# A change to a kernel

A Trainium2 kernel in Tile for eight cores. Each change is traced through the code before it is run; then its result is given, and at the end why.

## The inputs

From the reference program:

~~~python
D_MODEL = 1024
BATCH = 1
SEQ = 512
DEPTH = 1
D_CONV = 1024
CONV_K = 31
D_RNN = 1280
LRU_HEADS = 16
LRU_BLOCK = D_RNN // LRU_HEADS
LRU_CONV_K = 4
LRU_C = 8.0
D_FF = ((int(math.ceil(8 * D_MODEL / 3)) + 255) // 256) * 256
IN_SPLITS = (2 * D_CONV, D_RNN, D_RNN, D_MODEL, D_MODEL)
D_IN = sum(IN_SPLITS)
EPS = 1e-6
kernel_name = "hybrid_conformer_conv_rglru_gated_block"
_drawn_inputs = setup_float32
def setup_float32(seed: int = 0) -> dict:
    key = jax.random.key(0)
    ks = jax.random.split(key, 32)
    f32 = jnp.float32
    L = DEPTH
    def nrm(k, shape, fan_in, scale=1.0):
        return jax.random.normal(k, shape, f32) * (scale * fan_in ** -0.5)
    def small(k, shape, s=0.02):
        return jax.random.normal(k, shape, f32) * s
    x = jax.random.normal(ks[0], (BATCH, SEQ, D_MODEL), f32)
    a0 = jax.random.uniform(ks[16], (L, D_RNN), f32, 0.9, 0.999)
    lru_lambda = jnp.log(a0) - jnp.log1p(-a0)
    return {
        "x": x,
        "norm1_g": 1.0 + small(ks[1], (L, D_MODEL)),
        "w_in": nrm(ks[2], (L, D_MODEL, D_IN), D_MODEL),
        "b_in": small(ks[3], (L, D_IN)),
        "conv_dw_w": nrm(ks[4], (L, CONV_K, D_CONV), CONV_K),
        "conv_dw_b": small(ks[5], (L, D_CONV)),
        "conv_ln_g": 1.0 + small(ks[6], (L, D_CONV)),
        "conv_ln_b": small(ks[7], (L, D_CONV)),
        "conv_w_out": nrm(ks[8], (L, D_CONV, D_MODEL), D_CONV),
        "conv_b_out": small(ks[9], (L, D_MODEL)),
        "lru_conv_w": nrm(ks[10], (L, LRU_CONV_K, D_RNN), LRU_CONV_K),
        "lru_conv_b": small(ks[11], (L, D_RNN)),
        "lru_wa": nrm(ks[12], (L, LRU_HEADS, LRU_BLOCK, LRU_BLOCK), LRU_BLOCK),
        "lru_ba": small(ks[13], (L, D_RNN)),
        "lru_wx": nrm(ks[14], (L, LRU_HEADS, LRU_BLOCK, LRU_BLOCK), LRU_BLOCK),
        "lru_bx": small(ks[15], (L, D_RNN)),
        "lru_lambda": lru_lambda,
        "lru_w_out": nrm(ks[17], (L, D_RNN, D_MODEL), D_RNN),
        "w_mix_out": nrm(ks[18], (L, D_MODEL, D_MODEL), D_MODEL),
        "norm2_g": 1.0 + small(ks[19], (L, D_MODEL)),
        "ffn_w1": nrm(ks[20], (L, D_MODEL, D_FF), D_MODEL),
        "ffn_w3": nrm(ks[21], (L, D_MODEL, D_FF), D_MODEL),
        "ffn_w2": nrm(ks[22], (L, D_FF, D_MODEL), D_FF),
        "norm_f_g": 1.0 + small(ks[23], (D_MODEL,)),
    }
def setup_float32(seed=0):
    import zlib
    import numpy as np
    out = dict(_drawn_inputs(seed))
    spreads = {}
    factors = {'norm1_g': 5.179,
     'b_in': 2.971,
     'conv_dw_b': 16.362,
     'conv_ln_g': 40.078,
     'conv_ln_b': 42.212,
     'conv_b_out': 30.379,
     'lru_conv_b': 11.073,
     'lru_ba': 41.321,
     'lru_bx': 35.742,
     'norm2_g': 16.303,
     'norm_f_g': 24.489}
    for name, (base, spread) in spreads.items():
        noise = np.random.default_rng([zlib.crc32(name.encode()), seed]).standard_normal(out[name].shape)
        drawn = base * np.exp(spread * noise) if base else spread * noise
        out[name] = __import__('jax').numpy.asarray(drawn.astype(out[name].dtype))
    for name, factor in factors.items():
        out[name] = (out[name] * factor).astype(out[name].dtype)
    return out
def setup_inputs():
    return {k: jnp.asarray(v).astype(jnp.bfloat16) for k, v in setup_float32(0).items()}
~~~

## The kernel

This version passes the check below.

~~~python
from concourse import bass, mybir
from concourse.masks import make_identity
AF = mybir.ActivationFunctionType
ALU = mybir.AluOpType
E = mybir.EngineType
BF = mybir.dt.bfloat16
F32 = mybir.dt.float32
EIGHT = ("core_a", "core_b", "hbm")
GROUPS = [list(range(8))]
EPS = 1e-6
def input_shard_spec():
    return {
        "conv_dw_w": (None, None, EIGHT),
        "conv_dw_b": (None, EIGHT),
        "lru_conv_w": (None, None, EIGHT),
        "lru_conv_b": (None, EIGHT),
        "lru_wa": (None, EIGHT, None, None),
        "lru_wx": (None, EIGHT, None, None),
        "lru_ba": (None, EIGHT),
        "lru_bx": (None, EIGHT),
        "lru_lambda": (None, EIGHT),
        "ffn_w1": (None, None, EIGHT),
        "ffn_w3": (None, None, EIGHT),
        "ffn_w2": (None, EIGHT, None),
    }
def bc(ap, dim, n):
    a = ap.unsqueeze(dim)
    shape = list(a.shape)
    shape[dim] = n
    return a.broadcast_to(shape)
def kernel(tc, ins, outs):
    nc = tc.nc
    out = outs[0]
    from contextlib import ExitStack
    with ExitStack() as es:
        es.enter_context(nc.allow_low_precision("bf16 activations"))
        es.enter_context(nc.allow_non_contiguous_dma("weight slices"))
        es.enter_context(tc.manual_schedule(engines={E.PE, E.Activation, E.DVE, E.Pool, E.SP}))
        P = es.enter_context(tc.sbuf_pool(name="sb", bufs=1))
        PS = es.enter_context(tc.psum_pool(name="ps", bufs=8))
        reuse = dict(hs="junk0", gel0="junk1", gel1="thg", snd_h0="s8a", snd_h1="s8b",
                     xc="x0", xg="a_sb", xn="T0", un="T1", mb="hT4", squ="u2", sqx="hT6",
                     s1_0="x0", s1_1="x1", s1_2="x2", s3_0="hT0", s3_1="hT1", s3_2="hT2", sl_0="hT3", sl_1="hT4",
                     sl_2="s8a", fT0="a_sb", fT1="u2", fT2="s8b", snd_f0="T0", snd_f1="T1", snd_f2="A0", snd_f3="A1",
                     snd_o0="hT5", snd_o1="hT6", snd_o2="hT0", snd_o3="hT1", jo0="A20", jo1="A21", jo2="hT2", jo3="hT3", th00="x0", th01="x1", th10="x2", th11="x3", tha="y0",
                     snd_g="y1", mw2="hold", mw4="junk0", mw6="y0", w1_1="ma1",  IX0="th00", IX1="th10", mult0="y0m", mult1="y1m", w1_0="w_gab")
        def sb(shape, dt, name):
            return P.tile(shape, dt, name=name, tag=reuse.get(name, name))
        def ps(shape=(128, 512), dt=F32):
            return PS.tile(list(shape), dt, name="ps", tag="ps")
        def mm(o, l, r, start, stop, **kw):
            nc.tensor.matmul(o, lhsT=l, rhs=r, start=start, stop=stop, skip_group_check=True, **kw)
        rcv_g = sb([128, 8, 2, 64], BF, "rcv_g")
        rcv_h = sb([128, 8, 64], BF, "rcv_h")
        rcv_t = sb([128, 2, 64], BF, "rcv_t")
        rcv_u = sb([128, 8, 64], BF, "rcv_u")
        rcv_x = [sb([128, 8, 2, 64], BF, f"rcv_x{i}") for i in range(4)]
        rcv_r = sb([128, 8, 64], F32, "rcv_r")
        NJ = 4
        rcv_f = [sb([128, 1024], BF, f"rcv_f{j}") for j in range(NJ)]
        rcv_o = [sb([128, 1024], BF, f"rcv_o{j}") for j in range(NJ)]
        shared = [rcv_g, rcv_h, rcv_t, rcv_u, *rcv_x, rcv_r, *rcv_f, *rcv_o]
        cc = es.enter_context(
            tc.collective(replica_groups=GROUPS, shared_outs=[t[:] for t in shared], sems=len(shared))
        )
        nsem = [0]
        def a2a(dst, src):
            s = cc.sems[nsem[0]]
            nsem[0] += 1
            inc = cc.remote_dma_broadcast_einops(dst, src, remote_sem=s, rearrange="R p S f -> S p R f")
            cc.wait_inc(s, inc, acquire=[dst])
        def ag(dst, src):
            s = cc.sems[nsem[0]]
            nsem[0] += 1
            inc = cc.remote_dma_broadcast_einops(dst, src, remote_sem=s, repeat="R p f -> S p R f")
            cc.wait_inc(s, inc, acquire=[dst])
        wz = sb([128, 512], BF, "wz")
        nc.vector.memset(wz[:], 0.0)
        pw = ps()
        for i in range(9):
            mm(pw[:], wz[:, 0:128], wz[:], True, True)
        r1 = sb([8, 128], BF, "r1")
        rA = sb([14, 80], BF, "rA")
        rB = sb([6, 80], BF, "rB")
        rC = sb([34, 128], BF, "rC")
        rD = sb([26, 128], BF, "rD")
        x_sb = [sb([128, 1024], BF, f"x{i}") for i in range(4)]
        for i in range(4):
            (nc.sync if i % 2 == 0 else nc.scalar).dma_start(out=x_sb[i][:], in_=ins["x"][0, i * 128:(i + 1) * 128, :])
            if i == 0:
                nc.sync.dma_start(out=r1[:], in_=ins["norm1_g"][0].rearrange("(k p) -> k p", p=128))
        pid = nc.sync.partition_id()
        b_in = ins["b_in"]
        epst = sb([128, 1], F32, "epst")
        nc.gpsimd.memset(epst[:], EPS)
        hold = sb([128, 1], F32, "hold")
        nc.gpsimd.memset(hold[:], 0.0)
        ident = sb([128, 128], BF, "ident")
        make_identity(nc, ident[:])
        U = sb([128, 4, 540], BF, "U")
        nc.gpsimd.memset(U[:, :, 0:32], 0.0)
        zp = [sb([80, 515], BF, f"zp{h}") for h in range(2)]
        for h in range(2):
            nc.gpsimd.memset(zp[h][:, 0:3], 0.0)
        W4 = sb([128, 4, 8], F32, "W4")
        nc.gpsimd.memset(W4[:], 0.0)
        for o, n in ((4, "lru_lambda"), (0, "lru_ba"), (2, "lru_bx")):
            nc.gpsimd.dma_start(out=rB[o:o + 2, :], in_=ins[n][0].rearrange("(h p) -> h p", p=80))
        wab = [sb([80, 2, 80], BF, n) for n in ("lwa", "lwx")]
        w_in = ins["w_in"][0].rearrange("(k p) c -> p k c", p=128)
        def win(off, per, name, pieces):
            t = sb([128, 8, per], BF, name)
            n = 8 // pieces
            for i in range(pieces):
                nc.sync.dma_start(out=t[:, i * n:(i + 1) * n, :],
                                  in_=w_in[:, i * n:(i + 1) * n, bass.ds(pid * per + off, per)])
            return t
        w_rx = win(2048, 160, "w_rx", 2)
        for j, c in ((0, 2048), (2, 3328)):
            nc.sync.dma_start(out=rA[j:j + 2, :],
                              in_=b_in[0, bass.ds(pid * 160 + c, 160)].rearrange("(h p) -> h p", p=80))
        w_a = win(0, 128, "w_a", 2)
        for j, c in ((32, 0), (33, 1024)):
            nc.sync.dma_start(out=rC[j:j + 1, :], in_=b_in[:, bass.ds(pid * 128 + c, 128)])
        w_g = win(1024, 128, "w_g", 2)
        w_rg = win(3328, 160, "w_rg", 2)
        nc.sync.dma_start(out=rD[0:2, :], in_=b_in[0, bass.ds(pid * 256 + 4608, 256)].rearrange("(b p) -> b p", p=128))
        w_gab = win(4608, 256, "w_gab", 2)
        x_own = sb([64, 1024], BF, "x_own")
        nc.sync.dma_start(out=x_own[:], in_=ins["x"][0, bass.ds(pid * 64, 64), :])
        lw = sb([128, 10, 1024], BF, "lw")
        lwv = ins["lru_w_out"][0].rearrange("(r p) c -> p r c", p=160)
        for i in range(4):
            nc.sync.dma_start(out=lw[:, 2 * i:2 * i + 2, :], in_=lwv[0:128, 2 * i:2 * i + 2, :])
        lwt = ins["lru_w_out"][0].rearrange("(r p) c -> r p c", p=160)
        for i in range(2):
            nc.sync.dma_start(out=lw[:, 8 + i, :], in_=lwt[:, 128 + 16 * i:144 + 16 * i, :])
        bout = sb([1, 1024], BF, "bout")
        nc.sync.dma_start(out=bout[:], in_=ins["conv_b_out"][:, :])
        cw = sb([128, 8, 1024], BF, "cw")
        cwv = ins["conv_w_out"][0].rearrange("(k p) c -> p k c", p=128)
        for i in range(4):
            nc.sync.dma_start(out=cw[:, i * 2:(i + 1) * 2, :], in_=cwv[:, i * 2:(i + 1) * 2, :])
        mwv = ins["w_mix_out"][0].rearrange("(k p) c -> p k c", p=128)
        mwk = [None] * 8
        def load_mix(k, n):
            t = sb([128, n, 1024], BF, f"mw{k}")
            nc.sync.dma_start(out=t[:], in_=mwv[:, k:k + n, :])
            for i in range(n):
                mwk[k + i] = t[:, i, :]
        warm = sb([128, 1], F32, "warm")
        nc.scalar.activation(out=warm[:], in_=epst[:], func=AF.Sqrt)
        ones = sb([128, 128], BF, "ones")
        nc.vector.memset(ones[:], 1.0)
        quad = sb([128, 128], F32, "quad")
        sdel = sb([128, 32], BF, "sdel")
        nc.vector.tensor_tensor(out=sdel[:], in0=ident[:, 0:32], in1=ident[:, 32:64], op=ALU.add)
        for j in (2, 3):
            nc.vector.tensor_tensor(out=sdel[:], in0=sdel[:], in1=ident[:, j * 32:(j + 1) * 32], op=ALU.add)
        sel = sb([128, 32], BF, "sel")
        nc.vector.memset(sel[:, 16:32], 0.0)
        nc.vector.tensor_tensor(out=sel[:, 0:16], in0=sdel[:, 0:16], in1=sdel[:, 16:32], op=ALU.add)
        for q in range(4):
            nc.vector.tensor_copy(out=quad[:, q * 32:(q + 1) * 32], in_=sdel[:])
        def turn(rows, n, w, name):
            t = ps((w, n), BF)
            nc.tensor.transpose(t[:], rows[:], ident[:n, :n])
            c = sb([w, n], F32, name)
            nc.vector.tensor_copy(out=c[:], in_=t[:])
            return c
        ss = [sb([128, 1], F32, f"ss{i}") for i in range(4)]
        rs = [sb([128, 1], F32, f"rs{i}") for i in range(4)]
        dg = [sb([128, 128], BF, f"dg{i}") for i in range(4)]
        junk = [sb([128, 1024], BF, f"junk{i}") for i in range(2)]
        def sq_act(i):
            nc.scalar.activation(out=junk[0][:], in_=x_sb[i][:], func=AF.Square, accum_out=ss[i][:])
        def sq_dve(i):
            nc.vector.scalar_tensor_tensor(out=junk[1][:], in0=x_sb[i][:], scalar=1.0, in1=x_sb[i][:],
                                           op0=ALU.mult, op1=ALU.mult, accum_out=ss[i][:])
        def rsq(i):
            nc.scalar.activation(out=ss[i][:], in_=ss[i][:], func=AF.Sqrt, scale=1.0 / 1024, bias=epst[:])
        def dgs(i):
            nc.vector.reciprocal(out=rs[i][:], in_=ss[i][:])
            nc.vector.tensor_scalar(out=dg[i][:], in0=ident[:], scalar1=rs[i][:], scalar2=None, op0=ALU.mult)
        hTp = [sb([128, 2, 512], BF, f"hT{2 * i}") for i in range(4)]
        hT = [hTp[k // 2][:, k % 2, :] for k in range(8)]
        def turn_x(half):
            tk = [ps() for _ in range(4)]
            for i in range(2):
                for k in range(8):
                    c = k % 2 * 256 + i * 128
                    mm(tk[k // 2][:, c:c + 128], x_sb[half * 2 + i][:, k * 128:(k + 1) * 128],
                       dg[half * 2 + i][:], i == 0 and k % 2 == 0, True)
            return tk
        def evac_x(half, i, tk, ks=(0, 1)):
            o = hTp[i][:, :, half * 256:half * 256 + 256]
            t = tk[i][:].rearrange("p (k t) -> p k t", k=2)
            if i % 2 == 0:
                for k in ks:
                    nc.scalar.activation(out=o[:, k, :], in_=t[:, k, :], func=AF.Copy, scale=g1[:, 2 * i + k:2 * i + k + 1])
            else:
                nc.vector.tensor_tensor(out=o, in0=t, in1=bc(g1[:, 2 * i:2 * i + 2], 2, 256), op=ALU.mult)
        def proj(w, c0, m, t=None, ks=range(8), ts=slice(0, 512)):
            t = ps() if t is None else t
            for k in ks:
                mm(t[:m, 0:ts.stop - ts.start], w[:, k, c0:c0 + m], hT[k][:, ts], k == 0, k == 7)
            return t
        tr1 = ps((128, 8), BF)
        nc.tensor.transpose(tr1[:], r1[:], ident[:8, :8])
        sq_act(0)
        rsq(0)
        sq_dve(1)
        rsq(1)
        dgs(0)
        nc.gpsimd.dma_start(out=rA[4:12, :], in_=ins["lru_conv_w"][0].rearrange("k (h p) -> (k h) p", p=80))
        sq_act(2)
        g1 = sb([128, 8], F32, "g1")
        nc.vector.tensor_copy(out=g1[:], in_=tr1[:])
        dgs(1)
        nc.gpsimd.dma_start(out=rA[12:14, :], in_=ins["lru_conv_b"][0].rearrange("(h p) -> h p", p=80))
        tkA = turn_x(0)
        rsq(2)
        sq_dve(3)
        evac_x(0, 0, tkA, (0,))
        rsq(3)
        evac_x(0, 0, tkA, (1,))
        dgs(2)
        dgs(3)
        nc.gpsimd.dma_start(out=rC[0:31, :], in_=ins["conv_dw_w"][0])
        nc.gpsimd.dma_start(out=rC[31:32, :], in_=ins["conv_dw_b"][:, :])
        for t, n in zip(wab, ("lru_wa", "lru_wx")):
            nc.gpsimd.dma_start(out=t[:], in_=ins[n][0].rearrange("h i j -> i h j"))
        for i in range(1, 4):
            evac_x(0, i, tkA)
        tkB = turn_x(1)
        for i in range(4):
            evac_x(1, i, tkB)
        cA = turn(rA, 14, 80, "cA")
        d4 = sb([80, 8, 80], BF, "d4")
        nc.gpsimd.tensor_tensor(out=d4[:], in0=bc(ident[:80, :80], 1, 8), in1=bc(cA[:, 4:12], 2, 80), op=ALU.mult)
        for o, n in ((2, "conv_ln_g"), (10, "conv_ln_b"), (18, "norm2_g")):
            nc.gpsimd.dma_start(out=rD[o:o + 8, :], in_=ins[n][0].rearrange("(k p) -> k p", p=128))
        half = (slice(0, 256), slice(256, 512))
        trx = [[ps(), ps()], None]
        for k in range(8):
            for h in range(2):
                proj(w_rx, h * 80, 80, trx[0][h], (k,), half[0])
        cB = turn(rB, 6, 80, "cB")
        trx[1] = [ps(), ps()]
        for k in range(8):
            for h in range(2):
                proj(w_rx, h * 80, 80, trx[1][h], (k,), half[1])
        hb = sb([80, 4], F32, "hb")
        nc.vector.tensor_scalar(out=hb[:], in0=cB[:, 0:4], scalar1=0.5, scalar2=None, op0=ALU.mult)
        sp4 = sb([80, 2], F32, "sp4")
        nc.scalar.activation(out=sp4[:], in_=cB[:, 4:6], func=AF.Softplus, scale=-1.0)
        nc.scalar.activation(out=warm[:], in_=epst[:], func=AF.Tanh)
        xb = [sb([80, 512], BF, f"xb{h}") for h in range(2)]
        for h in range(2):
            nc.vector.tensor_scalar(out=zp[h][:, 3:259], in0=trx[0][h][:80, 0:256],
                                    scalar1=cA[:, h:h + 1], scalar2=None, op0=ALU.add)
        nc.scalar.activation(out=zp[0][:, 259:515], in_=trx[1][0][:80, 0:256], func=AF.Identity, bias=cA[:, 0:1])
        nc.vector.tensor_scalar(out=zp[1][:, 259:515], in0=trx[1][1][:80, 0:256], scalar1=cA[:, 1:2], scalar2=None,
                                op0=ALU.add)
        ta = proj(w_a, 0, 128)
        cC = turn(rC, 34, 128, "cC")
        a_sb = sb([128, 512], BF, "a_sb")
        nc.scalar.activation(out=a_sb[:], in_=ta[:], func=AF.Identity, bias=cC[:, 32:33])
        nc.vector.tensor_scalar(out=sp4[:], in0=sp4[:], scalar1=4.0, scalar2=None, op0=ALU.mult)
        hbg = sb([128, 1], F32, "hbg")
        nc.vector.tensor_scalar(out=hbg[:], in0=cC[:, 33:34], scalar1=0.5, scalar2=None, op0=ALU.mult)
        for q in range(2):
            for h in range(2):
                t = ps()
                for k in range(4):
                    mm(t[:80, 0:256], d4[:, 2 * k + h, :], zp[h][:, k + q * 256:k + q * 256 + 256], k == 0, k == 3)
                nc.vector.tensor_scalar(out=xb[h][:, q * 256:q * 256 + 256], in0=t[:80, 0:256],
                                        scalar1=cA[:, 12 + h:13 + h], scalar2=None, op0=ALU.add)
        for g in range(4):
            for j in range(4):
                n = 8 if j < 3 else 7
                src = cC[32 * g:32 * (g + 1), (2 - j) % 4:31:4]
                nc.gpsimd.tensor_scalar(out=W4[32 * j:32 * (j + 1), g, 8 - n:8], in0=src[:, 0:n],
                                        scalar1=0.5, scalar2=None, op0=ALU.mult)
        cL = sb([128, 4, 8, 32], BF, "cL")
        nc.gpsimd.tensor_tensor(
            out=cL[:].rearrange("p g i c -> p (g i) c"),
            in0=bc(sdel[:], 1, 32),
            in1=bc(W4[:].rearrange("p g i -> p (g i)"), 2, 32),
            op=ALU.mult,
        )
        th = [[sb([80, 512], F32, f"th{h}{gi}") for gi in range(2)] for h in range(2)]
        y = [sb([80, 512], F32, f"y{h}") for h in range(2)]
        T = [sb([80, 512], F32, f"T{h}") for h in range(2)]
        A = [sb([80, 512], F32, f"A{h}") for h in range(2)]
        A2 = [sb([80, 512], F32, f"A2{h}") for h in range(2)]
        V = T
        IX = [sb([80, 512], BF, f"IX{h}") for h in range(2)]
        def gates(h):
            for gi in range(2):
                t = ps()
                mm(t[:80, :], wab[gi][:, h, :], xb[h][:], True, True)
                nc.scalar.activation(out=th[h][gi][:], in_=t[:80, :], func=AF.Tanh, scale=0.5,
                                     bias=hb[:, 2 * gi + h:2 * gi + h + 1])
        def decay(h):
            nc.scalar.activation(out=T[h][:], in_=y[h][:], func=AF.Tanh)
            nc.scalar.activation(out=A2[h][:], in_=y[h][:], func=AF.Exp, scale=-2.0)
            nc.scalar.activation(out=A[h][:], in_=y[h][:], func=AF.Exp, scale=-1.0)
        def y_of(h):
            nc.vector.tensor_scalar(out=y[h][:], in0=th[h][0][:], scalar1=1.0, scalar2=sp4[:, h:h + 1], op0=ALU.add,
                                    op1=ALU.mult)
        def ix_of(h):
            nc.vector.scalar_tensor_tensor(out=IX[h][:], in0=th[h][1][:], scalar=1.0, in1=xb[h][:], op0=ALU.add,
                                           op1=ALU.mult)
        def v_of(h):
            nc.vector.scalar_tensor_tensor(out=V[h][:], in0=A2[h][:], scalar=1.0, in1=T[h][:], op0=ALU.add,
                                           op1=ALU.mult)
        tg = proj(w_g, 0, 128, None, range(0, 4))
        gates(0)
        gates(1)
        y_of(0)
        ix_of(0)
        y_of(1)
        proj(w_g, 0, 128, tg, range(4, 8))
        thg = sb([128, 512], BF, "thg")
        nc.scalar.activation(out=thg[:], in_=tg[:], func=AF.Tanh, scale=0.5, bias=hbg[:])
        u2 = sb([128, 512], BF, "u2")
        nc.vector.scalar_tensor_tensor(out=u2[:], in0=thg[:], scalar=1.0, in1=a_sb[:], op0=ALU.add, op1=ALU.mult)
        decay(0)
        decay(1)
        trg = [proj(w_rg, 0, 80), proj(w_rg, 80, 80)]
        for g in range(4):
            for j in range(4):
                o = U[32 * j:32 * (j + 1), g, 28 + j:540]
                i_ = u2[32 * g:32 * (g + 1), 0:512 - j]
                (nc.gpsimd if j == 3 else nc.vector).tensor_copy(out=o, in_=i_)
        ix_of(1)
        mu_ = [sb([80, 512], BF, f"mult{h}") for h in range(2)]
        hs = sb([80, 2, 512], BF, "hs")
        for h in range(2):
            v_of(h)
            nc.scalar.activation(out=mu_[h][:], in_=V[h][:], func=AF.Sqrt, scale=0.25)
        for h in range(2):
            nc.vector.tensor_tensor(out=IX[h][:], in0=IX[h][:], in1=mu_[h][:], op=ALU.mult)
            nc.vector.tensor_tensor_scan(out=hs[:, h, :], data0=A[h][:], data1=IX[h][:], initial=0.0,
                                         op0=ALU.mult, op1=ALU.add)
        cD = turn(rD, 26, 128, "cD")
        hbd = sb([128, 2], F32, "hbd")
        nc.vector.tensor_scalar(out=hbd[:], in0=cD[:, 0:2], scalar1=0.5, scalar2=None, op0=ALU.mult)
        tcv = ps()
        for i in range(8):
            for g in range(4):
                mm(tcv[32 * g:32 * (g + 1), :], cL[:, g, i, :], U[:, g, 4 * i:4 * i + 512], i == 0, i == 7,
                   tile_position=(0, 32 * g))
        snd_u = sb([128, 512], BF, "snd_u")
        nc.scalar.activation(out=snd_u[:], in_=tcv[:], func=AF.Identity, bias=cC[:, 31:32])
        a2a(rcv_u[:], snd_u[:].rearrange("p (s t) -> p s t", s=8))
        nc.scalar.copy(out=warm[:], in_=hold[:])
        load_mix(0, 2)
        load_mix(2, 2)
        squ = sb([128, 8, 64], BF, "squ")
        nc.gpsimd.tensor_tensor(out=squ[:], in0=rcv_u[:], in1=rcv_u[:], op=ALU.mult)
        for h in range(2):
            gel = sb([80, 512], BF, f"gel{h}")
            nc.scalar.activation(out=gel[:], in_=trg[h][:80, :], func=AF.Gelu_apprx_tanh, bias=cA[:, 2 + h:3 + h])
            snd_h = sb([80, 512], BF, f"snd_h{h}")
            nc.vector.tensor_tensor(out=snd_h[:], in0=hs[:, h, :], in1=gel[:], op=ALU.mult)
            sv = snd_h[:].rearrange("p (s t) -> p s t", s=8)
            if h == 0:
                a2a(rcv_h[0:80], sv)
            else:
                s = cc.sems[nsem[0]]
                nsem[0] += 1
                inc = cc.remote_dma_broadcast_einops(rcv_h[80:128], sv[0:48], remote_sem=s,
                                                     rearrange="R p S f -> S p R f")
                for i in range(2):
                    inc += cc.remote_dma_broadcast_einops(rcv_t[:, i, :], sv[48 + 16 * i:64 + 16 * i], remote_sem=s,
                                                          rearrange="R p S f -> S (R p) f")
                cc.wait_inc(s, inc, acquire=[rcv_h[80:128], rcv_t[:]])
        load_mix(4, 2)
        f2 = lambda t: t[:].rearrange("p s h t -> p s (h t)")
        snd_g = sb([128, 8, 2, 64], BF, "snd_g")
        tha = sb([128, 2, 512], BF, "tha")
        def gate_mm(gi, t=None):
            t = proj(w_gab, gi * 128, 128) if t is None else t
            nc.scalar.activation(out=tha[:, gi, :], in_=t[:], func=AF.Tanh, scale=0.5, bias=hbd[:, gi:gi + 1])
        def gate_fin(gi):
            nc.vector.tensor_scalar(out=snd_g[:, :, gi, :], in0=tha[:, gi, :].rearrange("p (s t) -> p s t", s=8),
                                    scalar1=0.5, scalar2=0.5, op0=ALU.mult, op1=ALU.add)
        gate_mm(0)
        gate_fin(0)
        gate = rcv_g[:].rearrange("p r b t -> p (r b) t")
        tgb = proj(w_gab, 128, 128, None, range(0, 2))
        ps_mu = ps()
        for r in range(8):
            mm(ps_mu[:, 0:64], ones[:], rcv_u[:, r, :], r == 0, r == 7)
        proj(w_gab, 128, 128, tgb, range(2, 4))
        ps_sq = ps()
        for r in range(8):
            mm(ps_sq[:, 0:64], ones[:], squ[:, r, :], r == 0, r == 7)
        proj(w_gab, 128, 128, tgb, range(4, 8))
        ps_b = ps()
        def lru_out():
            for r in range(10):
                rhs = rcv_h[:, r, :] if r < 8 else rcv_t[:, r - 8, :]
                for c in range(8):
                    mm(ps_b[:, c * 64:(c + 1) * 64], lw[:, r, c * 128:(c + 1) * 128], rhs, r == 0 and c == 0, r == 9)
        mu = sb([128, 64], F32, "mu")
        nc.vector.tensor_scalar(out=mu[:], in0=ps_mu[:, 0:64], scalar1=1.0 / 1024, scalar2=None, op0=ALU.mult)
        var = sb([128, 64], F32, "var")
        mu2 = sb([128, 64], F32, "mu2")
        nc.vector.tensor_tensor(out=mu2[:], in0=mu[:], in1=mu[:], op=ALU.mult)
        xc = sb([128, 8, 64], BF, "xc")
        nc.vector.tensor_tensor(out=xc[:], in0=rcv_u[:], in1=bc(mu[:], 1, 8), op=ALU.subtract)
        nc.vector.scalar_tensor_tensor(out=var[:], in0=ps_sq[:, 0:64], scalar=1.0 / 1024, in1=mu2[:], op0=ALU.mult,
                                       op1=ALU.subtract)
        nc.vector.tensor_scalar(out=var[:], in0=var[:], scalar1=0.0, scalar2=EPS, op0=ALU.max, op1=ALU.add)
        nc.scalar.activation(out=var[:], in_=var[:], func=AF.Sqrt)
        nc.scalar.activation(out=warm[:], in_=epst[:], func=AF.Silu)
        rv = sb([128, 64], F32, "rv")
        nc.vector.reciprocal(out=rv[:], in_=var[:])
        xg = sb([128, 8, 64], BF, "xg")
        nc.vector.tensor_tensor(out=xg[:], in0=xc[:], in1=bc(cD[:, 2:10], 2, 64), op=ALU.mult)
        gate_mm(1, tgb)
        xn = sb([128, 8, 64], BF, "xn")
        un = sb([128, 8, 64], BF, "un")
        for q in range(2):
            k4 = slice(4 * q, 4 * q + 4)
            nc.vector.tensor_tensor(out=xn[:, k4, :], in0=xg[:, k4, :], in1=bc(rv[:], 1, 4), op=ALU.mult)
            if q == 0:
                gate_fin(1)
                a2a(f2(rcv_g), f2(snd_g))
            nc.vector.tensor_tensor(out=xn[:, k4, :], in0=xn[:, k4, :], in1=bc(cD[:, 10 + 4 * q:14 + 4 * q], 2, 64),
                                    op=ALU.add)
            nc.scalar.activation(out=un[:, k4, :], in_=xn[:, k4, :], func=AF.Silu)
        FT = ((0, 128), (128, 128), (256, 96))
        w1k, w3k = [], []
        def load_up(i, which):
            lst, n, nm = ((w1k, "ffn_w1", "w1"), (w3k, "ffn_w3", "w3"))[which]
            v = ins[n][0].rearrange("(k p) c -> p k c", p=128)
            t = sb([128, 4, 352], BF, f"{nm}_{i}")
            nc.sync.dma_start(out=t[:], in_=v[:, i * 4:(i + 1) * 4, :])
            lst += [t[:, k, :] for k in range(4)]
        load_up(0, 0)
        load_mix(6, 2)
        load_up(0, 1)
        v3 = lambda t: t[:].rearrange("p (c t) -> p c t", c=8)
        lru_out()
        mb = sb([128, 8, 64], BF, "mb")
        nc.vector.tensor_tensor(out=mb[:], in0=v3(ps_b), in1=gate[:, 8:16, :], op=ALU.mult)
        ps_x = [ps() for _ in range(4)]
        for c in range(8):
            mm(ps_x[c // 2][:, c % 2 * 64:c % 2 * 64 + 64], x_own[:, c * 128:(c + 1) * 128], ident[:64, :64], c % 2 == 0,
               False)
        ps_a = [ps(), ps()]
        for c in range(8):
            mm(ps_a[c // 4][:, c % 4 * 64:c % 4 * 64 + 64], bout[:, c * 128:(c + 1) * 128], ones[0:1, 0:64], c % 4 == 0,
               False)
        for ks, hf in (((0, 1, 2, 3), (0, 1)), ((4, 5, 6, 7), (0,)), ((4, 5, 6, 7), (1,))):
            for k in ks:
                for h in hf:
                    for c in range(4 * h, 4 * h + 4):
                        mm(ps_a[h][:, c % 4 * 64:c % 4 * 64 + 64], cw[:, k, c * 128:(c + 1) * 128], un[:, k, :], False, k == 7)
        ma = [sb([128, 4, 64], BF, f"ma{h}") for h in range(2)]
        for h in range(2):
            k4 = slice(4 * h, 4 * h + 4)
            nc.vector.tensor_tensor(out=ma[h][:], in0=ps_a[h][:, 0:256].rearrange("p (c t) -> p c t", c=4),
                                    in1=gate[:, k4, :], op=ALU.mult)
            nc.vector.tensor_tensor(out=ma[h][:], in0=ma[h][:], in1=mb[:, k4, :], op=ALU.add)
        snd_x = [sb([128, 2, 64], BF, f"snd_x{i}") for i in range(4)]
        sqx = sb([128, 8, 64], BF, "sqx")
        def mix(i, ks):
            for c in range(2):
                for k in ks:
                    mm(ps_x[i][:, c * 64:(c + 1) * 64], mwk[k][:, (2 * i + c) * 128:(2 * i + c + 1) * 128],
                       ma[k // 4][:, k % 4, :], False, k == 7)
        mix(0, range(0, 4))
        mix(1, range(0, 4))
        for i in range(4):
            mix(i, range(4 if i < 2 else 0, 8))
            xq = ps_x[i][:, 0:128].rearrange("p (c t) -> p c t", c=2)
            nc.vector.tensor_tensor(out=snd_x[i][:], in0=xq, in1=bc(cD[:, 18 + 2 * i:20 + 2 * i], 2, 64), op=ALU.mult)
            ag(rcv_x[i][:].rearrange("p r c t -> p r (c t)"), snd_x[i][:].rearrange("p c t -> p (c t)"))
            nc.scalar.activation(out=sqx[:, 2 * i:2 * i + 2, :], in_=xq, func=AF.Square)
        load_up(1, 0)
        load_up(1, 1)
        w2 = [sb([n, 1024], BF, f"w2_{i}") for i, (o, n) in enumerate(FT)]
        for t, (o, n) in zip(w2, FT):
            nc.sync.dma_start(out=t[:], in_=ins["ffn_w2"][0, o:o + n, :])
        gF = sb([128, 256], BF, "gF")
        for q in range(4):
            nc.sync.dma_start(
                out=gF[q * 32:(q + 1) * 32, :],
                in_=bc(ins["norm_f_g"][q * 256:(q + 1) * 256], 0, 32),
            )
        x2r = sb([128, 8, 80], BF, "x2r")
        nc.gpsimd.memset(x2r[:, :, 64:80], 0.0)
        ps_v = ps()
        up = [[ps(), ps()] for _ in FT]
        def ffn_up(fi, cs):
            o, n = FT[fi]
            for w, t in zip((w1k, w3k), up[fi]):
                for c in cs:
                    mm(t[:n, :].rearrange("p (r t) -> p r t", r=8), w[c][:, o:o + n], rcv_x[c // 2][:, :, c % 2, :],
                       c == 0, c == 7)
        ffn_up(0, (0, 1))
        for r in range(8):
            mm(ps_v[:, 0:64], ones[:], sqx[:, r, :], r == 0, r == 7)
        rstd = sb([128, 64], F32, "rstd")
        nc.scalar.activation(out=rstd[:], in_=ps_v[:, 0:64], func=AF.Sqrt, scale=1.0 / 1024, bias=epst[:])
        nc.vector.reciprocal(out=rstd[:], in_=rstd[:])
        ag(rcv_r[:], rstd[:])
        for i in range(4):
            nc.scalar.copy(out=x2r[:, 2 * i:2 * i + 2, 0:64], in_=ps_x[i][:, 0:128].rearrange("p (c t) -> p c t", c=2))
        nc.scalar.activation(out=warm[:], in_=epst[:], func=AF.Silu)
        rB_ = rcv_r[:].rearrange("p r t -> p (r t)")
        ffn_up(0, (2, 3))
        for fi in (1, 2):
            ffn_up(fi, (0, 1, 2, 3))
        fT = []
        for fi, (o, n) in enumerate(FT):
            ffn_up(fi, range(4, 8))
            s1 = sb([n, 512], F32, f"s1_{fi}")
            s3 = sb([n, 512], BF, f"s3_{fi}")
            f = sb([n, 512], BF, f"fT{fi}")
            nc.vector.tensor_tensor(out=s1[:], in0=up[fi][0][:n, :], in1=rB_[:n, :], op=ALU.mult)
            sl = sb([n, 512], BF, f"sl_{fi}")
            nc.scalar.activation(out=sl[:], in_=s1[:], func=AF.Silu)
            nc.vector.tensor_tensor(out=s3[:], in0=up[fi][1][:n, :], in1=rB_[:n, :], op=ALU.mult)
            sjt = lambda t: t[:].rearrange("k (s j t) -> k j s t", s=8, j=NJ)
            nc.vector.tensor_tensor(out=f[:].rearrange("k (j s t) -> k j s t", s=8, j=NJ), in0=sjt(sl), in1=sjt(s3),
                                    op=ALU.mult)
            fT.append(f)
        nc.scalar.activation(out=warm[:], in_=epst[:], func=AF.Sqrt)
        down = {}
        CHUNKS = {j: ((0, 512), (512, 1024)) for j in range(NJ - 1)}
        CHUNKS[NJ - 1] = ((0, 512), (512, 768), (768, 1024))
        def ffn_down(j, fis, cs=None):
            if j not in down:
                down[j] = [ps() for _ in CHUNKS[j]]
            for fi in fis:
                w = fT[fi][:, j * 128:(j + 1) * 128]
                for c, (a, b) in enumerate(CHUNKS[j]):
                    if cs is None or c in cs:
                        mm(down[j][c][:, 0:b - a], w, w2[fi][:, a:b], fi == 0, fi == 2)
        sfs = {}
        def evac(j, c):
            if j not in sfs:
                sfs[j] = sb([128, 1024], BF, f"snd_f{j}")
            a, b = CHUNKS[j][c]
            if c == 1:
                nc.vector.tensor_copy(out=sfs[j][:, a:b], in_=down[j][c][:, 0:b - a])
            else:
                nc.scalar.copy(out=sfs[j][:, a:b], in_=down[j][c][:, 0:b - a])
        def scatter(j, done=()):
            for c in range(len(CHUNKS[j])):
                if c not in done:
                    evac(j, c)
            sf = sfs[j]
            send_f(j, ((0, 1024),))
        def send_f(j, cols):
            if (j, 0) not in fsem:
                fsem[j, 0] = cc.sems[nsem[0]]
                nsem[0] += 1
                fsem[j, 1] = 0
            for a, b in cols:
                fsem[j, 1] += cc.remote_dma_broadcast_einops(rcv_f[j][:, a:b], sfs[j][:, a:b], remote_sem=fsem[j, 0],
                                                             rearrange="R (S p) f -> S (R p) f")
                if b == 1024:
                    cc.wait_inc(fsem[j, 0], fsem[j, 1], acquire=[rcv_f[j][:]])
        fsem = {}
        ov = out[0].rearrange("(r j t) c -> j r t c", r=8, j=NJ)
        so, pg, snd_o = {}, {}, {}
        def weigh(j):
            pg[j] = sb([128, 256], F32, f"pg{j}")
            nc.vector.tensor_tensor(out=pg[j][:], in0=pso[j], in1=gF[:], op=ALU.mult)
        def gather(j, now=True):
            po = pso[j]
            for q in range(4):
                mm(po[32 * q:32 * q + 32], sel[:], rcv_f[j][:, q * 256:(q + 1) * 256], False, True,
                   tile_position=(0, 32 * q))
            jo = sb([128, 256], BF, f"jo{j}")
            so[j] = sb([128, 1], F32, f"so{j}")
            nc.scalar.activation(out=jo[:], in_=po, func=AF.Square, accum_out=so[j][:])
            if now:
                weigh(j)
        def finish(j):
            pp = ps()
            mm(pp[:, 0:1], quad[:], so[j][:], True, True)
            ro = sb([128, 1], F32, f"ro{j}")
            nc.scalar.activation(out=ro[:], in_=pp[:, 0:1], func=AF.Sqrt, scale=1.0 / 1024, bias=epst[:])
            nc.vector.reciprocal(out=ro[:], in_=ro[:])
            so_ = sb([128, 256], BF, f"snd_o{j}")
            nc.vector.tensor_scalar(out=so_[:], in0=pg[j][:], scalar1=ro[:], scalar2=None, op0=ALU.mult)
            snd_o[j] = so_
        def gather_out(j):
            so_ = snd_o[j]
            s = cc.sems[nsem[0]]
            nsem[0] += 1
            inc = 0
            for q in range(4):
                inc += cc.remote_dma_broadcast_einops(rcv_o[j][:, q * 256:(q + 1) * 256], so_[32 * q:32 * q + 16, :],
                                                      remote_sem=s, repeat="R t f -> S (R t) f")
            cc.wait_inc(s, inc, acquire=[rcv_o[j][:]])
            nc.sync.dma_start(out=ov[j], in_=rcv_o[j][:])
        pso = {}
        def residual(j):
            pso[j] = ps()[:, 0:256]
            for c in range(2):
                for q in range(4):
                    mm(pso[j][32 * q:32 * q + 32, c * 128:c * 128 + 128], x2r[:, 2 * q + c, j * 16:j * 16 + 32], ident[:],
                       c == 0, False, tile_position=(0, 32 * q))
        ffn_down(0, (0, 1))
        ffn_down(1, (0,))
        ffn_down(0, (2,))
        scatter(0)
        ffn_down(1, (1, 2))
        scatter(1)
        residual(0)
        ffn_down(2, (0, 1, 2))
        scatter(2)
        residual(1)
        gather(0)
        ffn_down(3, (0, 1, 2), (0,))
        finish(0)
        evac(3, 0)
        gather(1, False)
        ffn_down(3, (0, 1, 2), (1,))
        evac(3, 1)
        send_f(3, ((0, 512),))
        weigh(1)
        ffn_down(3, (0, 1, 2), (2,))
        evac(3, 2)
        send_f(3, ((512, 1024),))
        gather_out(0)
        finish(1)
        gather_out(1)
        residual(2)
        gather(2)
        residual(3)
        finish(2)
        gather_out(2)
        gather(3)
        finish(3)
        gather_out(3)
~~~

## The check

Each version is built for the chip and then run in the instruction-level simulator with its race detector on. The run must end, and the outputs must be finite and agree with the reference within bounds. A version can fail by a data race, a semaphore race, a deadlock, NaN or inf, wrong values, a read of memory that it has not written, or a refusal by the build. The simulator fills memory that was never written with NaN and refuses most reads of bytes that still belong to an earlier tile. Tile gives a tile its slot at its first write; tiles of one tag take their slots in the order in which the code first writes them, while other ready work may be reordered; a deadlock over slots is found when the kernel is built.

## Change 1, to the kernel above

~~~diff
--- before.py
+++ after.py
@@ -54,7 +54,9 @@
         rcv_h = sb([128, 8, 64], BF, "rcv_h")
         rcv_t = sb([128, 2, 64], BF, "rcv_t")
         rcv_u = sb([128, 8, 64], BF, "rcv_u")
-        rcv_x = [sb([128, 8, 2, 64], BF, f"rcv_x{i}") for i in range(4)]
+        XC = ((0, 1), (1, 2), (2, 4), (4, 6), (6, 8))
+        rcv_x = [sb([128, 8, b - a, 64], BF, f"rcv_x{i}") for i, (a, b) in enumerate(XC)]
+        xcol = [rcv_x[i][:, :, c - a, :] for i, (a, b) in enumerate(XC) for c in range(a, b)]
         rcv_r = sb([128, 8, 64], F32, "rcv_r")
         NJ = 4
         rcv_f = [sb([128, 1024], BF, f"rcv_f{j}") for j in range(NJ)]
@@ -359,7 +361,7 @@
         load_mix(0, 2)
         load_mix(2, 2)
         squ = sb([128, 8, 64], BF, "squ")
-        nc.gpsimd.tensor_tensor(out=squ[:], in0=rcv_u[:], in1=rcv_u[:], op=ALU.mult)
+        nc.gpsimd.tensor_tensor(out=squ[:, 0:4, :], in0=rcv_u[:, 0:4, :], in1=rcv_u[:, 0:4, :], op=ALU.mult)
         for h in range(2):
             gel = sb([80, 512], BF, f"gel{h}")
             nc.scalar.activation(out=gel[:], in_=trg[h][:80, :], func=AF.Gelu_apprx_tanh, bias=cA[:, 2 + h:3 + h])
@@ -387,8 +389,8 @@
         def gate_fin(gi):
             nc.vector.tensor_scalar(out=snd_g[:, :, gi, :], in0=tha[:, gi, :].rearrange("p (s t) -> p s t", s=8),
                                     scalar1=0.5, scalar2=0.5, op0=ALU.mult, op1=ALU.add)
+        nc.scalar.activation(out=squ[:, 4:8, :], in_=rcv_u[:, 4:8, :], func=AF.Square)
         gate_mm(0)
-        gate_fin(0)
         gate = rcv_g[:].rearrange("p r b t -> p (r b) t")
         tgb = proj(w_gab, 128, 128, None, range(0, 2))
         ps_mu = ps()
@@ -418,9 +420,9 @@
         nc.scalar.activation(out=var[:], in_=var[:], func=AF.Sqrt)
         nc.scalar.activation(out=warm[:], in_=epst[:], func=AF.Silu)
         rv = sb([128, 64], F32, "rv")
-        nc.vector.reciprocal(out=rv[:], in_=var[:])
         xg = sb([128, 8, 64], BF, "xg")
         nc.vector.tensor_tensor(out=xg[:], in0=xc[:], in1=bc(cD[:, 2:10], 2, 64), op=ALU.mult)
+        nc.vector.reciprocal(out=rv[:], in_=var[:])
         gate_mm(1, tgb)
         xn = sb([128, 8, 64], BF, "xn")
         un = sb([128, 8, 64], BF, "un")
@@ -428,11 +430,13 @@
             k4 = slice(4 * q, 4 * q + 4)
             nc.vector.tensor_tensor(out=xn[:, k4, :], in0=xg[:, k4, :], in1=bc(rv[:], 1, 4), op=ALU.mult)
             if q == 0:
-                gate_fin(1)
-                a2a(f2(rcv_g), f2(snd_g))
+                gate_fin(0)
             nc.vector.tensor_tensor(out=xn[:, k4, :], in0=xn[:, k4, :], in1=bc(cD[:, 10 + 4 * q:14 + 4 * q], 2, 64),
                                     op=ALU.add)
             nc.scalar.activation(out=un[:, k4, :], in_=xn[:, k4, :], func=AF.Silu)
+            if q == 0:
+                gate_fin(1)
+                a2a(f2(rcv_g), f2(snd_g))
         FT = ((0, 128), (128, 128), (256, 96))
         w1k, w3k = [], []
         def load_up(i, which):
@@ -448,10 +452,6 @@
         lru_out()
         mb = sb([128, 8, 64], BF, "mb")
         nc.vector.tensor_tensor(out=mb[:], in0=v3(ps_b), in1=gate[:, 8:16, :], op=ALU.mult)
-        ps_x = [ps() for _ in range(4)]
-        for c in range(8):
-            mm(ps_x[c // 2][:, c % 2 * 64:c % 2 * 64 + 64], x_own[:, c * 128:(c + 1) * 128], ident[:64, :64], c % 2 == 0,
-               False)
         ps_a = [ps(), ps()]
         for c in range(8):
             mm(ps_a[c // 4][:, c % 4 * 64:c % 4 * 64 + 64], bout[:, c * 128:(c + 1) * 128], ones[0:1, 0:64], c % 4 == 0,
@@ -461,27 +461,31 @@
                 for h in hf:
                     for c in range(4 * h, 4 * h + 4):
                         mm(ps_a[h][:, c % 4 * 64:c % 4 * 64 + 64], cw[:, k, c * 128:(c + 1) * 128], un[:, k, :], False, k == 7)
+        ps_x = [ps() for _ in range(4)]
+        for c in range(8):
+            mm(ps_x[c // 2][:, c % 2 * 64:c % 2 * 64 + 64], x_own[:, c * 128:(c + 1) * 128], ident[:64, :64], c % 2 == 0,
+               False)
         ma = [sb([128, 4, 64], BF, f"ma{h}") for h in range(2)]
         for h in range(2):
             k4 = slice(4 * h, 4 * h + 4)
             nc.vector.tensor_tensor(out=ma[h][:], in0=ps_a[h][:, 0:256].rearrange("p (c t) -> p c t", c=4),
                                     in1=gate[:, k4, :], op=ALU.mult)
             nc.vector.tensor_tensor(out=ma[h][:], in0=ma[h][:], in1=mb[:, k4, :], op=ALU.add)
-        snd_x = [sb([128, 2, 64], BF, f"snd_x{i}") for i in range(4)]
+        snd_x = [sb([128, b - a, 64], BF, f"snd_x{i}") for i, (a, b) in enumerate(XC)]
         sqx = sb([128, 8, 64], BF, "sqx")
-        def mix(i, ks):
-            for c in range(2):
-                for k in ks:
-                    mm(ps_x[i][:, c * 64:(c + 1) * 64], mwk[k][:, (2 * i + c) * 128:(2 * i + c + 1) * 128],
-                       ma[k // 4][:, k % 4, :], False, k == 7)
-        mix(0, range(0, 4))
-        mix(1, range(0, 4))
-        for i in range(4):
-            mix(i, range(4 if i < 2 else 0, 8))
-            xq = ps_x[i][:, 0:128].rearrange("p (c t) -> p c t", c=2)
-            nc.vector.tensor_tensor(out=snd_x[i][:], in0=xq, in1=bc(cD[:, 18 + 2 * i:20 + 2 * i], 2, 64), op=ALU.mult)
+        def mix(c, ks):
+            for k in ks:
+                mm(ps_x[c // 2][:, c % 2 * 64:c % 2 * 64 + 64], mwk[k][:, c * 128:(c + 1) * 128],
+                   ma[k // 4][:, k % 4, :], False, k == 7)
+        for c in range(4):
+            mix(c, range(0, 4))
+        for i, (a, b) in enumerate(XC):
+            for c in range(a, b):
+                mix(c, range(4 if c < 4 else 0, 8))
+            xq = ps_x[a // 2][:, a % 2 * 64:(a % 2 + b - a) * 64].rearrange("p (c t) -> p c t", c=b - a)
+            nc.vector.tensor_tensor(out=snd_x[i][:], in0=xq, in1=bc(cD[:, 18 + a:18 + b], 2, 64), op=ALU.mult)
             ag(rcv_x[i][:].rearrange("p r c t -> p r (c t)"), snd_x[i][:].rearrange("p c t -> p (c t)"))
-            nc.scalar.activation(out=sqx[:, 2 * i:2 * i + 2, :], in_=xq, func=AF.Square)
+            nc.scalar.activation(out=sqx[:, a:b, :], in_=xq, func=AF.Square)
         load_up(1, 0)
         load_up(1, 1)
         w2 = [sb([n, 1024], BF, f"w2_{i}") for i, (o, n) in enumerate(FT)]
@@ -501,9 +505,11 @@
             o, n = FT[fi]
             for w, t in zip((w1k, w3k), up[fi]):
                 for c in cs:
-                    mm(t[:n, :].rearrange("p (r t) -> p r t", r=8), w[c][:, o:o + n], rcv_x[c // 2][:, :, c % 2, :],
+                    mm(t[:n, :].rearrange("p (r t) -> p r t", r=8), w[c][:, o:o + n], xcol[c],
                        c == 0, c == 7)
-        ffn_up(0, (0, 1))
+        for fi in range(3):
+            ffn_up(fi, (0,))
+        ffn_up(0, (1,))
         for r in range(8):
             mm(ps_v[:, 0:64], ones[:], sqx[:, r, :], r == 0, r == 7)
         rstd = sb([128, 64], F32, "rstd")
@@ -516,7 +522,7 @@
         rB_ = rcv_r[:].rearrange("p r t -> p (r t)")
         ffn_up(0, (2, 3))
         for fi in (1, 2):
-            ffn_up(fi, (0, 1, 2, 3))
+            ffn_up(fi, (1, 2, 3))
         fT = []
         for fi, (o, n) in enumerate(FT):
             ffn_up(fi, range(4, 8))
~~~

### Trace

1. Hunks in order.
 - `XC` gives five pieces of `rcv_x` with 1, 1, 2, 2, 2 columns; `xcol` is a list of eight views; `shared` grows by one tile, and with it `sems`.
 - `squ` is split: Pool writes rows 0:4, ScalarE rows 4:8.
 - `gate_fin(0)`, `gate_fin(1)` and the `rcv_g` exchange move later; `reciprocal` of `var` moves after `xg`.
 - `ps_x` and its `x_own` matmuls move after the `ps_a` group.
 - `snd_x` has five tiles; `mix` takes one column; `sqx` and `cD` are indexed by `a:b`.
 - `ffn_up` reads `xcol[c]`; all three `fi` run column 0 before `ps_v`, and the later call drops column 0.

2. Do the five pieces index correctly? The comprehension gives c=0: piece 0, offset 0; c=1: piece 1, offset 0; c=2,3: piece 2, offsets 0,1; c=6,7: piece 4, offsets 0,1. Each view is [128, 8, 64], matching the output `"p (r t) -> p r t"` with r=8. The `ag` destination flattens to [128, 8, 64] or [128, 8, 128], and the source to [128, 64] or [128, 128]. The widths agree.

3. Are there enough semaphores? `shared` holds 4 + 5 + 1 + 4 + 4 = 18. The uses are `rcv_u` 1, `rcv_h` 2, `rcv_g` 1, `rcv_x` 5, `rcv_r` 1, `rcv_f` 4, `rcv_o` 4, which is 18. The h=1 send covers both `rcv_h[80:128]` and `rcv_t`, so the two counts match, with one semaphore per exchange.

4. Is all of `squ` written before `mm(ps_sq[:, 0:64], ones[:], squ[:, r, :], ...)`? Pool writes r=0..3 and `activation(out=squ[:, 4:8, :]...)` writes r=4..7, both earlier in the code. The ScalarE input `rcv_u` is covered by `acquire=[dst]`. Its tag `u2` last belonged to the `u2` tile, whose readers are the copies into `U`; those precede the convolution that produces `rcv_u`. SBUF operands suit both engines.

5. Could the moved gate code read early? `tha[:, 0, :]` is written in `gate_mm(0)` and read in the loop's q=0 trip; `tha[:, 1, :]` is written in `gate_mm(1, tgb)` before the loop. The send follows both writes of `snd_g`. `mw6` shares tag `y0` with `tha`, and its load is coded after `gate_fin(1)`, so the release exists before it. `rv` is still written before the first `xn`. Nothing is missing.

6. PSUM accumulation in `ps_x`. For bank c//2, the `x_own` matmul of the even column starts and clears the bank; the odd column finds its bits clear and overwrites. `mix(0..3, range(0, 4))` adds k=0..3, then k=4..7; columns 4..7 take all eight k. For i=0, `xq` is `ps_x[0][:, 0:64]`; for i=1 it is `[:, 64:128]`; for i=2 and a=2 it is `ps_x[1][:, 0:128]`; for i=4, `ps_x[3][:, 0:128]`. Sums are complete when read.

7. Does piece 0's DVE or ScalarE read of `ps_x[0]` collide with the matmuls of `mix(1, 4..7)` into the same bank? The Trainium skill's page "PSUM — Partial Sum Buffer" states that different engines on one bank and quadrant collide. Tile's tracker serializes same-bank accesses of two engines within a tensor, so these are ordered, at a cost in time only.

8. Banks at the moved `ps_x`. Live are `ps_b` (until `mb`), `ps_a` (2) and `ps_x` (4), so 7 at most, with `tgb`, `ps_mu` and `ps_sq` read earlier by coded instructions. `PS` has `bufs=8` of one bank each, so this place fits.

9. Banks in the feed-forward start. `ps_x` has a late reader: `nc.scalar.copy(out=x2r[...], in_=ps_x[i]...)`. All four banks stay held until those copies. Before the change, `ffn_up(0, (0, 1))` first wrote two tiles and then `ps_v` one: 4 + 2 + 1 = 7. The other four `up` tiles came after the copies.

10. Now `for fi in range(3): ffn_up(fi, (0,))` first-writes `up[0][0]`, `up[0][1]`, `up[1][0]`, `up[1][1]`, `up[2][0]`, `up[2][1]` ahead of `ps_v`. With `ps_x` the first four make 8, even if `ps_a` and `ps_b` are gone. `up[2][0]` would be the ninth, and then `up[2][1]` the tenth and `ps_v` the eleventh. None of the `up` tiles can be released, since each still lacks columns 1..7.

11. What frees a slot for `up[2][0]`? Only a `ps_x` tile, through its `x2r` copy on ScalarE. Ahead of that copy in ScalarE's code stands `nc.scalar.activation(out=rstd[:], in_=ps_v[:, 0:64], ...)`, which needs the `ps_v` matmuls. Those stand on TensorE after the `up[2]` matmuls, and `ps_v` is also later than `up[2]` in its tag's first-write order. The cycle is `up[2][0]` → `x2r` copy → `rstd` → `ps_v` → `up[2][0]`.

12. Could the copy be hoisted over `rstd`? Its own data are ready: `ps_x` is final and `x2r` has only a Pool memset of other columns. Free reordering would therefore break the cycle. The kernel, however, enters `tc.manual_schedule(engines={E.PE, E.Activation, ...})` with ScalarE and TensorE named, which reads as keeping the written order on them. ScalarE's queue is strict FIFO in hardware too, so no run-time escape remains once that order is emitted. How `manual_schedule` treats a slot-blocked order is not printed; this is the residual doubt.

13. Remaining places. `ffn_up(0, (1,))`, `(2, 3)` and `range(4, 8)` cover 1..7 once for fi=0; `(1, 2, 3)` and `range(4, 8)` do so for fi=1,2. Start is at c=0 only. `w1k[0]` and `w3k[0]` come from the i=0 loads. The values would be right if the order could run.

14. Weighing. Indices, semaphores, flags and the `squ` split close. The slot demand of 10 for `ps_x` plus `up`, against 8, closes into a cycle under written order and would be met at build. The forecast is a deadlock over PSUM slots, with the chance of a reordered `x2r` copy left for a pass.

Verdict before the run: it deadlocks (chance of passing: 14 in 100).

### Result

The version deadlocked.

~~~text
concourse.bass_interp.DeadlockException: Deadlock detected!
Tile ps_962 (needed by I-968, InstMatmult from kernel.py::52) is waiting for a slot of tag 'ps' (without tag= or offset=, a tile's tag is its name) of pool 'ps' (bufs=8); all of that tag's slots are held by ps_832, ps_833, ps_834, ps_835, ps_958, ps_959, ps_960, ps_961.
If the tiles on a line above must be live at the same time, raise bufs= for their tag or give some of them another tag.
Core 0, ins I-969, InstMatmult from kernel.py::52 deadlocked waiting for instruction I-968, InstMatmult from kernel.py::52 to start in instruction I-969
Core 0, ins I-970, InstMatmult from kernel.py::52 deadlocked waiting for instruction I-969, InstMatmult from kernel.py::52 to start in instruction I-970
~~~

## Trying a fix

Steps 10 and 11 found it. Likely ps_832 to ps_835 are `ps_x`, ps_958 to ps_961 are `up[0]` and `up[1]`, and ps_962 is `up[2][0]`, the ninth tile for bufs=8. I-968 would be its first matmul, and I-969 and I-970 queue behind it.

~~~diff
--- before.py
+++ after.py
@@ -508,7 +508,5 @@
                     mm(t[:n, :].rearrange("p (r t) -> p r t", r=8), w[c][:, o:o + n], xcol[c],
                        c == 0, c == 7)
-        for fi in range(3):
-            ffn_up(fi, (0,))
-        ffn_up(0, (1,))
+        ffn_up(0, (0, 1))
         for r in range(8):
             mm(ps_v[:, 0:64], ones[:], sqx[:, r, :], r == 0, r == 7)
@@ -521,4 +519,6 @@
         nc.scalar.activation(out=warm[:], in_=epst[:], func=AF.Silu)
         rB_ = rcv_r[:].rearrange("p r t -> p (r t)")
+        for fi in (1, 2):
+            ffn_up(fi, (0,))
         ffn_up(0, (2, 3))
         for fi in (1, 2):
~~~

Before the `x2r` copies the tag now holds four `ps_x`, two `up[0]` and `ps_v`, 7 of 8. `up[1]` and `up[2]` are first written after those copies, when `ps_x` can leave. Each column still runs once for every `fi`, with column 0 first. The five pieces, 18 semaphores and moved gate code stay; a race or slot fault behind them, hidden by the deadlock, is the remaining risk. Chance of passing: 88 in 100.

The patched version passed the check.

The pass confirms that with the first `up[1]` and `up[2]` matmuls behind the `x2r` copies in the code the slots suffice, and the check finds no second fault; the patched version was not run on a chip. The patch cures the fault for the check. It gives up column 0 of `fi` 1 and 2 ahead of `ps_v`. By the code, moving the `x2r` copies ahead of the `rstd` activation would also break this cycle and keep that early work, since they read only the finished `ps_x`; that was not run.

## Why change 1 failed

The rule comes from the code and the message: tag `ps` has `bufs=8`, and a tile keeps its slot until its last access, read or write, has run. A first write that needs a slot beyond these must not stand, in one engine's order or in the tag's first-write order, ahead of work on which the release of that slot depends. Before the change only two `up` tiles were first written ahead of `ps_v`, 4 + 2 + 1 = 7, so the `x2r` copies were reached before the other four `up` tiles asked for slots.

On a chip. The build stops while the instructions are being ordered, so no program exists and nothing reaches a chip.

The trace in hindsight. The forecast was right. Steps 9 to 11 decided it and hold. Step 12 rested on a guess about `manual_schedule`, "reads as keeping the written order". The result settles that doubt for this case: the `x2r` copies did not move ahead to free a slot. The pass of the patched version, whose six `up` tiles are unchanged in number, agrees that the place of their first writes was at fault.

To carry over. When matmuls into new PSUM tiles are moved earlier under a manual schedule, count the slots held at each first write, and follow the instruction that frees the next slot back through its own engine's order to see whether it depends on the blocked write.
